# Hybrid layer: convolution, pooling, differential-attention and Conformer branches, then gated feed-forward

A Trainium2 kernel in Tile, and a series of changes to it. Each change is traced through the code, then its result is given.

The kernel streams its weights in chunks of eight 128-column units; each chunk is split into `hi` and `lo` halves, and `mm3` makes three matmuls per unit into a PSUM tile of the tag `bank`, which has eight slots. A counter, `state["unit"]`, drives an event list: `at` and `after` queue functions, and `unit` adds `width` to the counter and then runs each event that has come due before it returns the weights. Squares of the input collect in `total`, `input_norm` and `spread_norm` turn them into `rs`, and four branches (gated Conformer convolution, short convolution, pooling, differential attention) are projected, gated and merged before the output projection and a gated feed-forward. Attention runs as events between projections: `scores` leads to `values`, `values` to `weighted`, and `weighted` to `head_out`, which writes `od`. Tile orders all engines from the reads and writes of each tile; most short-lived SBUF tiles share the ten slots of the tag `tmp`.

## The inputs

The reference program's inputs, by name, type and shape:

~~~text
x: float32 [1, 512, 1024]
mix_norm: float32 [1, 1024]
w_in: float32 [1, 1024, 8704]
sc_conv: float32 [1, 3, 512]
sc_out: float32 [1, 512, 1024]
pool_w: float32 [1, 4, 128, 256]
pool_scale: float32 [1, 1024]
conf_conv: float32 [1, 31, 512]
conf_conv_b: float32 [1, 512]
conf_ln_g: float32 [1, 512]
conf_ln_b: float32 [1, 512]
conf_out: float32 [1, 512, 1024]
q_norm: float32 [1, 64]
k_norm: float32 [1, 64]
lambda_q1: float32 [1, 64]
lambda_k1: float32 [1, 64]
lambda_q2: float32 [1, 64]
lambda_k2: float32 [1, 64]
diff_subln: float32 [1, 128]
diff_out: float32 [1, 512, 1024]
w_o: float32 [1, 1024, 1024]
ffn_norm: float32 [1, 1024]
ffn_up: float32 [1, 1024, 5632]
ffn_conv: float32 [1, 3, 5632]
ffn_down: float32 [1, 2816, 1024]
~~~

## The kernel

This version passes the check below.

~~~python
import math
from contextlib import ExitStack
import concourse.bass as bass
import concourse.tile as tile
from concourse import mybir
from concourse._compat import with_exitstack
from concourse.masks import make_identity
F32 = mybir.dt.float32
F32R = mybir.dt.float32r
AF = mybir.ActivationFunctionType
ALU = mybir.AluOpType
AX = mybir.AxisListType
P = 128
T = 512
D = 1024
KD = D // P
HEADS = 4
HD = 64
DFF = 2816
NP = DFF // P
WINDOWS = (2, 4, 8, 16)
CK = 31
EPS = 1e-6
LAM_INIT = 0.8 - 0.6 * math.exp(0.0)
CW = 1024
TW = T + 16
GW = T + CK - 1
MID = 35
LEAD = 96
TAIL = 120
UPC = CW // P
AHEAD = 2
STEP = 13
TAP0 = 32
TAP1 = 560
VLAG = 8
OLAG = 8
WARM = 8
START = 2
PIECES = 4
PLAG = 8
NLAG = 11
ALAG = 6
HP = 0
RLAG = 6
QLAG = 24
MANUAL = []
LAG = 20
NEG = -1.0e30
COLS = {}
_n = 0
for _name, _w in (
    ("mix_norm", 8), ("ffn_norm", 8), ("sc_conv", 12), ("conf_conv", 4 * CK), ("conf_b", 4),
    ("ln_g", 4), ("ln_b", 4), ("pool_scale", 8), ("q_norm", 1), ("k_norm", 1), ("subln", 1),
    ("lam", 4 * HD), ("ffn_conv", 3 * 2 * NP),
):
    COLS[_name] = _n
    _n += _w
NCOLS = _n
NG = 16
@with_exitstack
def hybrid_layer_kernel(ctx: ExitStack, tc: tile.TileContext, xT: bass.AP, w: bass.AP, cols: bass.AP, out: bass.AP):
    nc = tc.nc
    const = ctx.enter_context(tc.tile_pool(name="const", bufs=1))
    big = ctx.enter_context(tc.tile_pool(name="big", bufs=1))
    wp = ctx.enter_context(tc.tile_pool(name="wp", bufs=3))
    mid = ctx.enter_context(tc.tile_pool(name="mid", bufs=MID))
    tmp = ctx.enter_context(tc.tile_pool(name="tmp", bufs=10))
    wide = ctx.enter_context(tc.tile_pool(name="wide", bufs=4))
    sm = ctx.enter_context(tc.tile_pool(name="sm", bufs=4))
    psum = ctx.enter_context(tc.tile_pool(name="psum", bufs=8, space=bass.MemoryType.PSUM))
    def bank(name):
        return psum.tile([P, T], F32, tag="bank", name=name)
    def t2(name, dt=F32):
        return tmp.tile([P, TW], dt, tag="tmp", name=name)[:, :T]
    def m2(name, dt=F32R):
        return mid.tile([P, T], dt, tag="mid", name=name)
    def padded(name, n, pool=tmp, tag="tmp", width=TW):
        t = pool.tile([P, width], F32, tag=tag, name=name)
        nc.gpsimd.memset(t[:, :n], 0.0)
        return t
    chunks = []
    n_chunks = w.shape[0]
    early = []
    def fetch(c, pieces=1):
        raw = wp.tile([P, CW], F32, tag="raw", name=f"wr{c}", bufs=2)
        for i in range(pieces):
            s = slice(i * CW // pieces, (i + 1) * CW // pieces)
            nc.sync.dma_start(raw[:, s], w[c][:, s])
        return raw
    def load_chunk(pieces=1):
        c = len(chunks)
        raw = early.pop(0) if early else fetch(c)
        hi = wp.tile([P, CW], F32R, tag="whi", name=f"wh{c}", bufs=3)
        lo = wp.tile([P, CW], F32R, tag="wlo", name=f"wl{c}", bufs=3)
        with tc.high_priority(HP):
            for i in range(pieces):
                s = slice(i * CW // pieces, (i + 1) * CW // pieces)
                nc.scalar.copy(hi[:, s], raw[:, s])
                nc.vector.tensor_tensor(out=lo[:, s], in0=raw[:, s], in1=hi[:, s].bitcast(F32), op=ALU.subtract)
        chunks.append((hi, lo))
    events = []
    state = {"unit": 0}
    def at(u, f):
        events.append((u, len(events), f))
        events.sort(key=lambda e: e[:2])
    def after(d, f):
        at(state["unit"] + d, f)
    def unit(width=1):
        u = state["unit"]
        state["unit"] += width
        while events and events[0][0] <= u:
            events.pop(0)[2]()
        c, o = divmod(u, UPC)
        while len(chunks) <= min(c + AHEAD, n_chunks - 1):
            load_chunk()
        s = slice(o * P, (o + width) * P)
        return chunks[c][0][:, s], chunks[c][1][:, s]
    def mm3(ps, a, b, start, stop):
        nc.tensor.matmul(ps, a[0], b[0], start=start, stop=False)
        nc.tensor.matmul(ps, a[0], b[1], start=False, stop=False)
        nc.tensor.matmul(ps, a[1], b[0], start=False, stop=stop)
    def project(ps, act):
        n = len(act)
        for k in range(n):
            mm3(ps, unit(), act[k], k == 0, k == n - 1)
    def project_pair(names, act):
        n = len(act)
        pss = [bank(x) for x in names]
        ws = [[] for _ in names]
        for i, ps in enumerate(pss):
            for k in range(n):
                ws[i].append(unit())
                if k < n - 1:
                    mm3(ps, ws[i][k], act[k], k == 0, False)
        for i, ps in enumerate(pss):
            mm3(ps, ws[i][n - 1], act[n - 1], n == 1, True)
        return pss
    def split(src, name, scale=None, dst=None):
        hi, lo = dst or (m2(name + "h"), m2(name + "l"))
        if scale is None:
            nc.scalar.copy(hi, src)
            nc.vector.tensor_tensor(out=lo, in0=src, in1=hi.bitcast(F32), op=ALU.subtract)
        else:
            nc.scalar.activation(hi, src, AF.Copy, scale=scale)
            nc.vector.scalar_tensor_tensor(
                out=lo, in0=src, scalar=scale, in1=hi.bitcast(F32), op0=ALU.mult, op1=ALU.subtract)
        return hi, lo
    def tsplit(src, name):
        return split(src, name, dst=(t2(name + "h", F32R), t2(name + "l", F32R)))
    gains = const.tile([P, LEAD], F32, name="gains")[:, :NG]
    ones32 = const.tile([P, P], F32, name="ones32")
    ones = const.tile([P, P], F32R, name="ones")
    ident = const.tile([P, P], F32, name="ident")
    total = const.tile([P, T], F32, name="total")
    mask = const.tile([P, T], F32, name="mask")
    rs = const.tile([P, T], F32, name="rs")
    colt = const.tile([P, NCOLS - NG], F32, name="colt")
    def col(name, i=0, n=1):
        o = COLS[name] + i
        return gains[:, o:o + n] if o < NG else colt[:, o - NG:o - NG + n]
    nc.gpsimd.memset(ones32, 1.0)
    nc.scalar.copy(ones, ones32)
    xin = [big.tile([P, 4, T], F32, tag=f"od{i}", name=f"xin{i}") for i in range(2)]
    hs = big.tile([P, KD, 2, T], F32R, name="hs")
    at_ = [big.tile([P, 4, T], F32R, name=f"at{i}") for i in range(2)]
    xt = [xin[k // 4][:, k % 4, :] for k in range(KD)]
    raw = []
    def raw_in(k):
        raw.append(split(xt[k], f"raw{k}", scale=col("mix_norm", k)))
    nc.sync.dma_start(xt[0], xT[0])
    nc.sync.dma_start(gains, cols[:, :NG])
    early.append(fetch(0, 2))
    nc.sync.dma_start(xt[1], xT[1])
    early.append(fetch(1))
    nc.sync.dma_start(xin[0][:, 2:4, :], xT[2:4].rearrange("k p t -> p k t"))
    nc.sync.dma_start(xin[1], xT[4:8].rearrange("k p t -> p k t"))
    zeros = t2("zeros", F32R)
    nc.vector.memset(zeros.bitcast(F32), 0.0)
    warm = psum.tile([P, T], F32, tag="bank", name="warm")
    for i in range(WARM):
        nc.tensor.matmul(warm, zeros[:, :P], zeros, start=True, stop=True)
    def add_square(total, src, first, name, eng=None):
        q = total if first else t2(name)
        nc.scalar.activation(q, src, AF.Square)
        if not first:
            (eng or nc.vector).tensor_tensor(out=total, in0=total, in1=q, op=ALU.add)
    with tc.manual_schedule(engines={mybir.EngineType.Activation, mybir.EngineType.DVE}):
        raw_in(0)
        load_chunk(PIECES)
        raw_in(1)
        load_chunk(2)
        for k in range(2):
            add_square(total, xt[k], k == 0, f"sq{k}", nc.gpsimd)
    nc.sync.dma_start(colt, cols[:, NG:])
    if MANUAL:
        ctx.enter_context(tc.manual_schedule(engines={getattr(mybir.EngineType, e) for e in MANUAL}))
    epsc = const.tile([P, 1], F32, name="epsc")
    nc.gpsimd.memset(epsc, EPS)
    make_identity(nc, ident)
    nc.gpsimd.memset(mask, 0.0)
    nc.gpsimd.affine_select(
        out=mask[:, T - P:], in_=mask[:, T - P:], pattern=[[-1, P]], base=0, channel_multiplier=1,
        compare_op=ALU.is_ge, fill=NEG)
    inv = const.tile([P, 16], F32, name="inv")
    for i in range(15):
        nc.gpsimd.memset(inv[:, i:i + 1], 1.0 / (i + 1))
    half = const.tile([P, 32 + TAIL], F32, name="half")[:, :32]
    nc.gpsimd.memset(half, -0.5)
    def rsqrt(ps, scale, dst, name):
        v = t2(name + "v")
        nc.scalar.activation(v, ps, AF.Identity, scale=scale, bias=epsc)
        s = t2(name + "s")
        nc.scalar.activation(s, v, AF.Ln)
        nc.scalar.activation(dst, s, AF.Exp, scale=-0.5)
        nc.vector.tensor_tensor(out=s, in0=dst, in1=dst, op=ALU.mult)
        nc.vector.scalar_tensor_tensor(out=s, in0=s, scalar=-0.5, in1=v, op0=ALU.mult, op1=ALU.mult)
        nc.vector.scalar_tensor_tensor(out=dst, in0=s, scalar=1.5, in1=dst, op0=ALU.add, op1=ALU.mult)
        return dst
    def rsqrt_small(sums, scale, n, name):
        v = sm.tile([P, 32], F32, tag="rv", name=f"{name}v")
        nc.vector.tensor_scalar(out=v[:, :n], in0=sums, scalar1=scale, scalar2=EPS, op0=ALU.mult, op1=ALU.add)
        r = sm.tile([P, 32], F32, tag="rr", name=f"{name}r")
        nc.gpsimd.tensor_tensor(out=r[:, :n], in0=v[:, :n], in1=half[:, :n], op=ALU.pow)
        return r
    def colsum(total, name):
        a = tsplit(total, name)
        ps = bank(name)
        nc.tensor.matmul(ps, ones, a[0], start=True, stop=False)
        nc.tensor.matmul(ps, ones, a[1], start=False, stop=True)
        return ps
    rsT = const.tile([P, 4], F32, name="rsT")
    rs2T = const.tile([P, 4], F32, name="rs2T")
    glus = [padded(f"glu{j}", CK - 1, wide, "wide", GW) for j in range(4)]
    def conf_glu(j, pa, pg):
        g = t2(f"g{j}")
        nc.vector.tensor_tensor(out=g, in0=pg, in1=rs, op=ALU.mult)
        nc.scalar.activation(g, g, AF.Sigmoid)
        nc.vector.tensor_tensor(out=g, in0=g, in1=rs, op=ALU.mult)
        nc.vector.tensor_tensor(out=glus[j][:, CK - 1:], in0=pa, in1=g, op=ALU.mult)
    first = [bank(f"ca{i}") for i in range(4)]
    def input_norm():
        ps = bank("ss1")
        for t in range(4):
            nc.tensor.matmul(ps[:, t:t + 1], total[:, t * P:(t + 1) * P], ones32[:, :1], start=True, stop=True)
        r = rsqrt_small(ps[:, :4], 1.0 / D, 4, "r1")
        nc.vector.tensor_copy(rsT, r[:, :4])
        nc.vector.scalar_tensor_tensor(
            out=rs2T, in0=rsT, scalar=1.0 / HD, in1=rsT, op0=ALU.mult, op1=ALU.mult)
        after(RLAG, spread_norm)
    def spread_norm():
        pb = bank("rsb")
        for t in range(4):
            nc.tensor.matmul(
                pb[:, t * P:(t + 1) * P], rsT[:, t:t + 1].broadcast_to([P, P]), ident, start=True, stop=True)
        nc.scalar.copy(rs, pb)
        conf_glu(0, *first[:2])
        conf_glu(1, *first[2:])
    for k in range(KD):
        if k >= 2:
            raw_in(k)
            add_square(total, xt[k], k == 0, f"sq{k}", nc.gpsimd)
        for ps in first:
            mm3(ps, unit(), raw[k], k == 0, k == KD - 1)
    input_norm()
    h = []
    def norm(k):
        t = t2(f"hn{k}")
        nc.vector.scalar_tensor_tensor(
            out=t, in0=xt[k], scalar=col("mix_norm", k), in1=rs, op0=ALU.mult, op1=ALU.mult)
        h.append(split(t, f"h{k}", dst=(hs[:, k, 0, :], hs[:, k, 1, :])))
    for j in range(2, 4):
        pa, pg = bank(f"pa{j}"), bank(f"pg{j}")
        project(pa, raw)
        project(pg, raw)
        conf_glu(j, pa, pg)
    for k in range(KD):
        after(NLAG * k, lambda k=k: norm(k))
    acc31 = [None] * 4
    def tap(j, i):
        wc = col("conf_conv", j * CK + i)
        if i == 0:
            acc31[j] = m2(f"cacc{j}", F32)
            nc.vector.tensor_scalar(
                out=acc31[j], in0=glus[j][:, :T], scalar1=wc, scalar2=col("conf_b", j), op0=ALU.mult, op1=ALU.add)
        else:
            nc.vector.scalar_tensor_tensor(
                out=acc31[j], in0=glus[j][:, i:i + T], scalar=wc, in1=acc31[j], op0=ALU.mult, op1=ALU.add)
    def time_major(name):
        pss = [bank(f"{name}{t}") for t in range(4)]
        for k in range(KD):
            wk = unit(4)
            for t in range(4):
                a = (raw[k][0][:, t * P:(t + 1) * P], raw[k][1][:, t * P:(t + 1) * P])
                mm3(pss[t], a, wk, k == 0, k == KD - 1)
        return pss
    def grouped(a):
        return a.rearrange("p (g d) -> p g d", d=HD)
    def qk_norm(name, pss):
        rows = []
        for t in range(4):
            q = t2(f"{name}q{t}")
            nc.scalar.activation(q, pss[t], AF.Square)
            sums = sm.tile([P, 8], F32, tag="sums", name=f"{name}ss{t}")
            nc.vector.tensor_reduce(out=sums, in_=grouped(q), op=ALU.add, axis=AX.X)
            nc.vector.tensor_scalar(
                out=sums, in0=sums, scalar1=rs2T[:, t:t + 1], scalar2=EPS, op0=ALU.mult, op1=ALU.add)
            nc.gpsimd.tensor_tensor(out=sums, in0=sums, in1=half[:, :8], op=ALU.pow)
            rows.append(sums)
        def apply(t):
            n = m2(f"{name}n{t}", F32)
            nc.vector.scalar_tensor_tensor(
                out=grouped(n), in0=grouped(pss[t]), scalar=rsT[:, t:t + 1],
                in1=rows[t].unsqueeze(2).broadcast_to([P, 8, HD]), op0=ALU.mult, op1=ALU.mult)
            rows[t] = n
        for t in range(4):
            after(ALAG + 2 * t, lambda t=t: apply(t))
        return rows
    def qk_heads(name, rows, gain):
        heads = []
        for i in range(HEADS):
            pt = bank(f"{name}T{i}")
            for t in range(4):
                nc.tensor.transpose(pt[:, t * P:(t + 1) * P], rows[t][:, i * P:(i + 1) * P], ident)
            heads.append(split(pt, f"{name}h{i}", scale=gain))
        return heads
    qg = const.tile([P, 1], F32, name="qg")
    nc.vector.tensor_scalar(out=qg, in0=col("q_norm"), scalar1=HD ** -0.5, scalar2=None, op0=ALU.mult)
    og = const.tile([P, 1], F32, name="og")
    nc.vector.tensor_scalar(out=og, in0=col("subln"), scalar1=1.0 - LAM_INIT, scalar2=None, op0=ALU.mult)
    lamt = t2("lamt")[:, :2 * HD].rearrange("p (a d) -> p a d", d=HD)
    lv = col("lam", 0, 4 * HD).rearrange("p (a d) -> p a d", d=HD)
    for i in range(2):
        nc.vector.tensor_tensor(out=lamt[:, i, :], in0=lv[:, 2 * i, :], in1=lv[:, 2 * i + 1, :], op=ALU.mult)
    lam2 = sm.tile([P, 2], F32, tag="lam2", name="lam2")
    nc.vector.tensor_reduce(out=lam2, in_=lamt, op=ALU.add, axis=AX.X)
    lam = const.tile([P, 1], F32, name="lamc")
    taps = [(j, i) for j in range(4) for i in range(CK)]
    u1, u2 = state["unit"] + TAP0, state["unit"] + TAP1
    for n, (j, i) in enumerate(taps):
        at(u1 + (u2 - u1) * n // len(taps), lambda j=j, i=i: tap(j, i))
    qrows = qk_norm("q", time_major("q"))
    qT, kT = [], []
    after(QLAG, lambda: qT.extend(qk_heads("q", qrows, qg)))
    krows = qk_norm("k", time_major("k"))
    after(QLAG, lambda: kT.extend(qk_heads("k", krows, col("k_norm"))))
    vps = time_major("v")
    od = [big.tile([P, HEADS, T], F32R, tag=f"od{i}", name=f"od{i}") for i in range(2)]
    v = [split(vps[t], f"v{t}", scale=rsT[:, t:t + 1]) for t in range(4)]
    nc.scalar.activation(lam2, lam2, AF.Exp)
    nc.vector.tensor_tensor(out=lam, in0=lam2[:, 0:1], in1=lam2[:, 1:2], op=ALU.subtract)
    nc.vector.tensor_scalar(out=lam, in0=lam, scalar1=LAM_INIT, scalar2=None, op0=ALU.add)
    def scores(i, hd):
        n = (i + 1) * P
        qs = slice(i * P, n)
        sc = [bank(f"sc{i}{hd}{m}") for m in range(2)]
        for a, b, s0, s1 in ((0, 0, True, False), (0, 1, False, False), (1, 0, False, True)):
            for m in range(2):
                r = slice(m * HD, (m + 1) * HD)
                nc.tensor.matmul(sc[m][:, :n], qT[hd][a][r, qs], kT[hd][b][r, :n], start=s0, stop=s1)
        st = sm.tile([P, 4], F32, tag="st", name=f"st{i}{hd}")
        ps = []
        for m in range(2):
            p = t2(f"p{i}{hd}{m}")
            nc.vector.tensor_tensor_reduce(
                out=p[:, :n], in0=sc[m][:, :n], in1=mask[:, T - n:], scale=-1.0, scalar=-NEG, op0=ALU.add, op1=ALU.min,
                accum_out=st[:, m:m + 1])
            nc.scalar.activation(
                p[:, :n], p[:, :n], AF.Exp, bias=st[:, m:m + 1], scale=-1.0, accum_out=st[:, 2 + m:3 + m])
            ps.append(p)
        nc.vector.reciprocal(st[:, 2:4], st[:, 2:4])
        nc.vector.tensor_tensor(out=st[:, 3:4], in0=st[:, 3:4], in1=lam, op=ALU.mult)
        nc.scalar.activation(ps[1][:, :n], ps[1][:, :n], AF.Copy, scale=st[:, 3:4])
        nc.vector.scalar_tensor_tensor(
            out=ps[0][:, :n], in0=ps[0][:, :n], scalar=st[:, 2:3], in1=ps[1][:, :n],
            op0=ALU.mult, op1=ALU.subtract)
        after(LAG, lambda: values(i, hd, ps[0]))
    def values(i, hd, a):
        n = (i + 1) * P
        pt = bank(f"aT{i}{hd}")
        for j in range(i + 1):
            js = slice(j * P, (j + 1) * P)
            nc.tensor.transpose(pt[:, js], a[:, js], ident)
        split(pt[:, :n].rearrange("p (j q) -> p j q", q=P), "",
              dst=tuple(x[:, :i + 1, i * P:n] for x in at_))
        if i == 3:
            after(VLAG, lambda: weighted(hd))
    def weighted(hd):
        po = bank(f"o{hd}")
        vs = slice(hd * P, (hd + 1) * P)
        for j in range(4):
            q = slice(j * P, T)
            mm3(po[:, q], (v[j][0][:, vs], v[j][1][:, vs]), (at_[0][:, j, q], at_[1][:, j, q]), j == 0, j == 3)
        q = t2(f"oq{hd}")
        nc.scalar.activation(q, po, AF.Square)
        a = tsplit(q, f"oq{hd}")
        after(OLAG, lambda: head_out(hd, po, a))
    def head_out(hd, po, a):
        ps = bank(f"os{hd}")
        nc.tensor.matmul(ps, ones, a[0], start=True, stop=False)
        nc.tensor.matmul(ps, ones, a[1], start=False, stop=True)
        r = rsqrt(ps, 1.0 / P, t2(f"or{hd}"), f"or{hd}")
        nc.vector.scalar_tensor_tensor(out=r, in0=po, scalar=og, in1=r, op0=ALU.mult, op1=ALU.mult)
        split(r, "", dst=(od[0][:, hd, :], od[1][:, hd, :]))
    u0 = state["unit"] + START
    for n in range(16):
        at(u0 + STEP * n, lambda n=n: scores(n % 4, n // 4))
    ysc = []
    def sc_in(j):
        pc = bank(f"c{j}")
        project(pc, h)
        c = t2(f"cs{j}")
        nc.scalar.copy(c, pc)
        px = bank(f"x{j}")
        project(px, h)
        u = padded(f"u{j}", 2)
        nc.vector.tensor_tensor(out=u[:, 2:2 + T], in0=px, in1=c, op=ALU.mult)
        nc.scalar.activation(c, u[:, 2:2 + T], AF.Copy, scale=col("sc_conv", j * 3 + 2))
        for i in (1, 0):
            nc.vector.scalar_tensor_tensor(
                out=c, in0=u[:, i:i + T], scalar=col("sc_conv", j * 3 + i), in1=c, op0=ALU.mult, op1=ALU.add)
        pb = bank(f"b{j}")
        project(pb, h)
        nc.vector.tensor_tensor(out=c, in0=pb, in1=c, op=ALU.mult)
        ysc.append(split(c, f"ysc{j}"))
    ypool = []
    def pool_in(g):
        win = WINDOWS[g]
        pp = bank(f"pi{g}")
        project(pp, h)
        x = padded(f"px{g}", 16)
        nc.scalar.copy(x[:, 16:16 + T], pp)
        cur, w2 = x, 1
        while w2 < win:
            nxt = tmp.tile([P, TW], F32, tag="tmp", name=f"ps{g}_{w2}")
            lo = 2 * w2 - 1
            nc.gpsimd.tensor_tensor(
                out=nxt[:, lo:16 + T], in0=cur[:, lo:16 + T], in1=cur[:, lo - w2:16 + T - w2], op=ALU.add)
            cur, w2 = nxt, 2 * w2
        after(PLAG, lambda: pool_out(g, win, x, cur))
    def pool_out(g, win, x, cur):
        o = t2(f"po{g}")
        nc.vector.scalar_tensor_tensor(
            out=o, in0=cur[:, 16:16 + T], scalar=1.0 / win, in1=x[:, 16:16 + T], op0=ALU.mult, op1=ALU.subtract)
        n = win - 1
        e = sm.tile([P, 16], F32, tag="edge", name=f"pe{g}")
        nc.vector.tensor_tensor(out=e[:, :n], in0=cur[:, 16:16 + n], in1=inv[:, :n], op=ALU.mult)
        nc.vector.tensor_tensor(out=o[:, :n], in0=e[:, :n], in1=x[:, 16:16 + n], op=ALU.subtract)
        ypool.append(split(o, f"yp{g}"))
    for j in range(4):
        sc_in(j)
    for g in range(4):
        pool_in(g)
    acc = [None] * KD
    merged = []
    def gate(m, name, keep=False):
        pg = bank(f"gt{name}{m}")
        project(pg, h)
        g = m2(f"sg{name}{m}", F32) if keep else t2(f"sg{name}{m}")
        nc.scalar.activation(g, pg, AF.Sigmoid)
        return g
    def merge(m, py, g, scale=None, first=False, last=False):
        o = m2(f"acc{m}", F32) if first else g
        if scale is None:
            nc.vector.tensor_tensor(out=o, in0=py, in1=g, op=ALU.mult)
        else:
            nc.vector.scalar_tensor_tensor(out=o, in0=py, scalar=scale, in1=g, op0=ALU.mult, op1=ALU.mult)
        if first:
            acc[m] = o
        else:
            nc.vector.tensor_tensor(out=acc[m], in0=acc[m], in1=o, op=ALU.add)
        if last:
            merged.append(split(acc[m], f"mg{m}"))
    def mixed(m, name, act):
        py = bank(f"y{name}{m}")
        project(py, act)
        return py
    for m in range(KD):
        py = mixed(m, "s", ysc)
        merge(m, py, gate(m, "s"), first=True)
    for m in range(KD):
        py = mixed(m, "p", [ypool[m // 2]])
        merge(m, py, gate(m, "p"), scale=col("pool_scale", m))
    ydiff = [(od[0][:, i, :], od[1][:, i, :]) for i in range(HEADS)]
    for m in range(KD):
        py = mixed(m, "d", ydiff)
        merge(m, py, gate(m, "d"))
    yconf = []
    gates = []
    def norm_mean():
        t = t2("cm")
        nc.vector.tensor_tensor(out=t, in0=acc31[0], in1=acc31[1], op=ALU.add)
        for j in (2, 3):
            nc.vector.tensor_tensor(out=t, in0=t, in1=acc31[j], op=ALU.add)
        mu = colsum(t, "mu")
        for j in range(4):
            nc.vector.scalar_tensor_tensor(
                out=acc31[j], in0=mu, scalar=-1.0 / 512, in1=acc31[j], op0=ALU.mult, op1=ALU.add)
            add_square(total, acc31[j], j == 0, f"cv{j}")
    def norm_out():
        rl = rsqrt(colsum(total, "var"), 1.0 / 512, t2("rl"), "rl")
        for j in range(4):
            a = acc31[j]
            nc.vector.tensor_tensor(out=a, in0=a, in1=rl, op=ALU.mult)
            nc.scalar.activation(a, a, AF.Silu, scale=col("ln_g", j), bias=col("ln_b", j))
            yconf.append(split(a, f"yc{j}"))
    for m in range(KD):
        if m == 2:
            while events:
                events.pop(0)[2]()
            norm_mean()
        if m == 4:
            norm_out()
        gates.append(gate(m, "c", True))
    for m in range(KD):
        merge(m, mixed(m, "c", yconf), gates[m], last=True)
    x1 = []
    for m in range(KD):
        x1.append(wide.tile([P, GW], F32, tag="wide", name=f"x1{m}")[:, :T] if m < 4 else m2(f"x1{m}", F32))
        nc.sync.dma_start(x1[m], xT[m])
    x2 = []
    def wo_out(m, ps):
        nc.vector.tensor_tensor(out=x1[m], in0=ps, in1=x1[m], op=ALU.add)
        x2.append(split(x1[m], f"x2{m}", scale=col("ffn_norm", m), dst=(hs[:, m, 0, :], hs[:, m, 1, :])))
        add_square(total, x1[m], m == 0, f"sr{m}")
    pss = project_pair(["wo0", "wo1"], merged)
    for m in range(2):
        wo_out(m, pss[m])
    for m in range(2, KD):
        ps = bank(f"wo{m}")
        project(ps, merged)
        wo_out(m, ps)
    acts = []
    def ffn_conv(ps, p, half):
        u = padded(f"f{p}{half}", 2)
        nc.vector.tensor_tensor(out=u[:, 2:2 + T], in0=ps, in1=rs, op=ALU.mult)
        c = t2(f"fc{p}{half}")
        o = (half * NP + p) * 3
        nc.scalar.activation(c, u[:, 2:2 + T], AF.Copy, scale=col("ffn_conv", o + 2))
        for i in (1, 0):
            nc.vector.scalar_tensor_tensor(
                out=c, in0=u[:, i:i + T], scalar=col("ffn_conv", o + i), in1=c, op0=ALU.mult, op1=ALU.add)
        return c
    for p in range(NP):
        if p == 0:
            pss = project_pair(["fg0", "fu0"], x2)
            rsqrt(colsum(total, "ss2"), 1.0 / D, rs, "r2")
        else:
            pss = [bank(f"fg{p}"), bank(f"fu{p}")]
            for ps in pss:
                project(ps, x2)
        g = ffn_conv(pss[0], p, 0)
        nc.scalar.activation(g, g, AF.Silu)
        u = ffn_conv(pss[1], p, 1)
        nc.vector.tensor_tensor(out=g, in0=g, in1=u, op=ALU.mult)
        home = od if p < 4 else at_ if p < 8 else None
        dst = home and (home[0][:, p % 4, :], home[1][:, p % 4, :])
        acts.append(split(g, f"a{p}", dst=dst))
    for m in range(KD):
        ps = bank(f"dn{m}")
        project(ps, acts)
        o = t2(f"out{m}")
        for c in (slice(0, T),) if m < KD - 1 else (slice(0, T // 2), slice(T // 2, T)):
            nc.vector.tensor_tensor(out=o[:, c], in0=ps[:, c], in1=x1[m][:, c], op=ALU.add)
            nc.sync.dma_start(out[m][:, c], o[:, c])
def _layout(x, mix_norm, w_in, sc_conv, sc_out, pool_w, pool_scale, conf_conv, conf_conv_b, conf_ln_g, conf_ln_b,
            conf_out, q_norm, k_norm, lambda_q1, lambda_k1, lambda_q2, lambda_k2, diff_subln, diff_out, w_o,
            ffn_norm, ffn_up, ffn_conv, ffn_down):
    import numpy as np
    f = np.float32
    xT = np.ascontiguousarray(np.asarray(x, f)[0].T.reshape(KD, P, T))
    def blocks(a):
        a = np.asarray(a, f)
        return a.reshape(a.shape[0] // P, P, a.shape[1] // P, P)
    w_in = np.asarray(w_in, f)[0]
    win = blocks(w_in)
    so, co, do, wo = (blocks(np.asarray(a, f)[0]) for a in (sc_out, conf_out, diff_out, w_o))
    up, dn = blocks(np.asarray(ffn_up, f)[0]), blocks(np.asarray(ffn_down, f)[0])
    pw = np.asarray(pool_w, f)[0]
    parts = []
    def tile_of(b, m):
        parts.extend(b[k, :, m, :] for k in range(b.shape[0]))
    for k in range(KD):
        parts.extend(win[k, :, m, :] for m in (16, 20, 17, 21))
    for j in range(2, 4):
        tile_of(win, 16 + j)
        tile_of(win, 20 + j)
    for c0 in (3072, 3584, 4096):
        parts.extend(w_in[k * P:(k + 1) * P, c0:c0 + 512] for k in range(KD))
    for j in range(4):
        for base in (4, 8, 0):
            tile_of(win, base + j)
    for g in range(4):
        tile_of(win, 12 + g)
    for br, outs in ((0, so), (1, None), (3, do), (2, None)):
        for m in range(KD):
            if br == 2:
                tile_of(win, 36 + br * 8 + m)
                continue
            if outs is None:
                parts.append(pw[m // 2][:, (m % 2) * P:(m % 2 + 1) * P])
            else:
                tile_of(outs, m)
            tile_of(win, 36 + br * 8 + m)
    for m in range(KD):
        tile_of(co, m)
    for m in range(KD):
        tile_of(wo, m)
    for p in range(NP):
        tile_of(up, p)
        tile_of(up, NP + p)
    for m in range(KD):
        tile_of(dn, m)
    stream = np.concatenate(parts, axis=1)
    w = np.ascontiguousarray(stream.reshape(P, -1, CW).transpose(1, 0, 2))
    def chan(v):
        v = np.asarray(v, f)
        return v.reshape(-1, P).T
    def taps(c):
        c = np.asarray(c, f)[0]
        return c.reshape(c.shape[0], -1, P).transpose(2, 1, 0).reshape(P, -1)
    def twice(v):
        v = np.asarray(v, f)[0]
        return np.concatenate([v, v])[:, None]
    lam = np.concatenate([np.asarray(a, f)[0] for a in (lambda_q1, lambda_k1, lambda_q2, lambda_k2)])
    cols = np.concatenate([
        chan(mix_norm), chan(ffn_norm), taps(sc_conv), taps(conf_conv), chan(conf_conv_b), chan(conf_ln_g),
        chan(conf_ln_b), chan(pool_scale), twice(q_norm), twice(k_norm), chan(diff_subln),
        np.broadcast_to(lam, (P, lam.size)), taps(ffn_conv)], axis=1)
    return {"xT": xT, "w": w, "cols": np.ascontiguousarray(cols)}
def kernel(**inputs):
    import numpy as np
    import concourse.bacc as bacc
    from concourse.bass_utils import run_bass_kernel_spmd
    arrays = _layout(**inputs)
    nc = bacc.Bacc("TRN2", target_bir_lowering=False, num_devices=1)
    args = [
        nc.dram_tensor(n, a.shape, mybir.dt.from_np(a.dtype), kind="ExternalInput").ap() for n, a in arrays.items()]
    args.append(nc.dram_tensor("outT", (KD, P, T), F32, kind="ExternalOutput").ap())
    with tile.TileContext(nc) as tc:
        hybrid_layer_kernel(tc, *args)
    r = run_bass_kernel_spmd(nc, [arrays], core_ids=[0])
    o = np.asarray(r.results[0]["outT"])
    return np.ascontiguousarray(o.reshape(D, T).T)[None]
~~~

## The check

Each version is built for the chip and then run in the instruction-level simulator with its race detector on. The run must end, and the outputs must be finite and agree with the reference within bounds. A version can fail by a data race (a PSUM bank conflict among them), a semaphore race, a deadlock, NaN or inf, wrong values, a read of memory that it has not written, or a refusal by the build. The simulator fills memory that was never written with NaN and refuses most reads of bytes that still belong to an earlier tile. Tile gives a tile its slot at its first write; tiles of one tag take their slots in the order in which the code first writes them, while other ready work may be reordered; a deadlock over slots is found when the kernel is built.

## Change 1, to the kernel above

~~~diff
--- before.py
+++ after.py
@@ -34,7 +34,7 @@
 TAP0 = 32
 TAP1 = 560
 VLAG = 8
-OLAG = 8
+OLAG = 13
 WARM = 8
 START = 2
 PIECES = 4
~~~

This change raises `OLAG` from 8 to 13, so `head_out` is queued five units later after `weighted`. Two things are to be checked: whether the ten `tmp` slots suffice in code order while the `tsplit` halves of `oq{hd}` wait for `head_out`, and whether the eight PSUM `bank` slots suffice while `po` is held for the longer span.

The `scores` events stand at units 162 + 13n. An `after(d, ...)` inside an event at unit u lands at u + 1 + d, because `unit` adds `width` first. For `hd` 1 the fourth `scores` is at 253, `values` at 274, `weighted` at 283 and `head_out` at 297, so both `tsplit` halves stay live across `pool_in`. The fullest point lies between units 287 and 288. `x` and `cur` of `g` 2, the kept `p` of unit 279 and the two halves make five, and `pool_in(3)` adds `x`, `cur` and `nxt`. Eight of ten `tmp` slots are taken.

`po` is held 14 units, and `weighted` comes every 52, so one `po` is live at a time. At unit 344 `py`, `pg`, `po` and two score tiles are live: five of eight banks. At 297 `head_out` adds its `ps` to `py`, `pg` and `po`, which makes four. The last `head_out` falls at unit 401, and `ydiff` is first read at unit 456.

Verdict: it passes the check.

Result: the version passed the check.

## Change 2, to the kernel above

This one passes the check and is taken as given; some later changes start from it.

~~~diff
--- before.py
+++ after.py
@@ -42,6 +42,8 @@
 NLAG = 11
 ALAG = 6
 HP = 0
+SQ0 = 8
+SQS = 4
 RLAG = 6
 QLAG = 24
 MANUAL = []
~~~

## Change 3, on top of change 2

~~~diff
--- before.py
+++ after.py
@@ -192,8 +192,6 @@
         load_chunk(PIECES)
         raw_in(1)
         load_chunk(2)
-        for k in range(2):
-            add_square(total, xt[k], k == 0, f"sq{k}", nc.gpsimd)
     nc.sync.dma_start(colt, cols[:, NG:])
     if MANUAL:
         ctx.enter_context(tc.manual_schedule(engines={getattr(mybir.EngineType, e) for e in MANUAL}))
@@ -352,14 +350,21 @@
     nc.scalar.activation(lam2, lam2, AF.Exp)
     nc.vector.tensor_tensor(out=lam, in0=lam2[:, 0:1], in1=lam2[:, 1:2], op=ALU.subtract)
     nc.vector.tensor_scalar(out=lam, in0=lam, scalar1=LAM_INIT, scalar2=None, op0=ALU.add)
-    def scores(i, hd):
+    def scores(*pair):
+        banks = [[bank(f"sc{i}{hd}{m}") for m in range(2)] for i, hd in pair]
+        for (i, hd), sc in zip(pair, banks):
+            score_matmuls(i, hd, sc)
+        for (i, hd), sc in zip(pair, banks):
+            softmax(i, hd, sc)
+    def score_matmuls(i, hd, sc):
         n = (i + 1) * P
         qs = slice(i * P, n)
-        sc = [bank(f"sc{i}{hd}{m}") for m in range(2)]
         for a, b, s0, s1 in ((0, 0, True, False), (0, 1, False, False), (1, 0, False, True)):
             for m in range(2):
                 r = slice(m * HD, (m + 1) * HD)
                 nc.tensor.matmul(sc[m][:, :n], qT[hd][a][r, qs], kT[hd][b][r, :n], start=s0, stop=s1)
+    def softmax(i, hd, sc):
+        n = (i + 1) * P
         st = sm.tile([P, 4], F32, tag="st", name=f"st{i}{hd}")
         ps = []
         for m in range(2):
@@ -405,8 +410,8 @@
         nc.vector.scalar_tensor_tensor(out=r, in0=po, scalar=og, in1=r, op0=ALU.mult, op1=ALU.mult)
         split(r, "", dst=(od[0][:, hd, :], od[1][:, hd, :]))
     u0 = state["unit"] + START
-    for n in range(16):
-        at(u0 + STEP * n, lambda n=n: scores(n % 4, n // 4))
+    for n in range(8):
+        at(u0 + 2 * STEP * n, lambda n=n: scores((2 * n % 4, n // 2), (2 * n % 4 + 1, n // 2)))
     ysc = []
     def sc_in(j):
         pc = bank(f"c{j}")
~~~

This change removes the two `add_square` calls from the manual-schedule block and issues `scores` in pairs, with matmuls and `softmax` in separate functions. Two things are to be checked: whether `total` holds the squares of `xt[0]` and `xt[1]` before the loop adds to it, and whether the eight `bank` slots can hold four score tiles beside the other live PSUM tiles.

`total` is a `const` tile. The manual-schedule block now holds only `raw_in` and `load_chunk`, which write `mid` and `wp` tiles. The first line that touches `total` is therefore in the unit loop, under `if k >= 2:`, with `k` equal to 2. There the argument `k == 0` is False, so `q = total if first else t2(name)` takes a fresh `tmp` tile and the `AF.Square` activation writes only `q`. The next instruction, `tensor_tensor(out=total, in0=total, in1=q, op=ALU.add)` on `nc.gpsimd`, reads `total` before any instruction has written it. The one call on the input with `first` True belonged to `k` 0, in the deleted lines. The squares of `xt[0]` and `xt[1]` are lost as well.

The banks hold. A pair writes four score tiles before `softmax` reads them. At unit 318, inside the gate of `m` 2, `py` and `pg` are live beside them, which is six of eight. The read of `total` comes long before that, at `k` 2 of the first loop.

Verdict: it reads memory that it has not written, or goes out of bounds.

Result: the version read memory that it had not written, or went out of bounds.

~~~text
RuntimeError: Attempt to read data for sbuf tensor total_83 (id: 10) accessed memory that's uninitialized
~~~

## Change 4, on top of change 2

This one passes the check and is taken as given; a later change starts from it.

~~~diff
--- before.py
+++ after.py
@@ -42,7 +42,7 @@
 NLAG = 11
 ALAG = 6
 HP = 0
-SQ0 = 8
+SQ0 = 12
 SQS = 4
 RLAG = 6
 QLAG = 24
~~~

## Change 5, on top of change 4

~~~diff
--- before.py
+++ after.py
@@ -192,8 +192,6 @@
         load_chunk(PIECES)
         raw_in(1)
         load_chunk(2)
-        for k in range(2):
-            add_square(total, xt[k], k == 0, f"sq{k}", nc.gpsimd)
     nc.sync.dma_start(colt, cols[:, NG:])
     if MANUAL:
         ctx.enter_context(tc.manual_schedule(engines={getattr(mybir.EngineType, e) for e in MANUAL}))
@@ -259,12 +257,13 @@
         conf_glu(0, *first[:2])
         conf_glu(1, *first[2:])
     for k in range(KD):
+        at(SQ0 + SQS * k, lambda k=k: add_square(total, xt[k], k == 0, f"sq{k}"))
+    at(SQ0 + SQS * KD, input_norm)
+    for k in range(KD):
         if k >= 2:
             raw_in(k)
-            add_square(total, xt[k], k == 0, f"sq{k}", nc.gpsimd)
         for ps in first:
             mm3(ps, unit(), raw[k], k == 0, k == KD - 1)
-    input_norm()
     h = []
     def norm(k):
         t = t2(f"hn{k}")
@@ -352,14 +351,21 @@
     nc.scalar.activation(lam2, lam2, AF.Exp)
     nc.vector.tensor_tensor(out=lam, in0=lam2[:, 0:1], in1=lam2[:, 1:2], op=ALU.subtract)
     nc.vector.tensor_scalar(out=lam, in0=lam, scalar1=LAM_INIT, scalar2=None, op0=ALU.add)
-    def scores(i, hd):
+    def scores(*pair):
+        banks = [[bank(f"sc{i}{hd}{m}") for m in range(2)] for i, hd in pair]
+        for (i, hd), sc in zip(pair, banks):
+            score_matmuls(i, hd, sc)
+        for (i, hd), sc in zip(pair, banks):
+            softmax(i, hd, sc)
+    def score_matmuls(i, hd, sc):
         n = (i + 1) * P
         qs = slice(i * P, n)
-        sc = [bank(f"sc{i}{hd}{m}") for m in range(2)]
         for a, b, s0, s1 in ((0, 0, True, False), (0, 1, False, False), (1, 0, False, True)):
             for m in range(2):
                 r = slice(m * HD, (m + 1) * HD)
                 nc.tensor.matmul(sc[m][:, :n], qT[hd][a][r, qs], kT[hd][b][r, :n], start=s0, stop=s1)
+    def softmax(i, hd, sc):
+        n = (i + 1) * P
         st = sm.tile([P, 4], F32, tag="st", name=f"st{i}{hd}")
         ps = []
         for m in range(2):
@@ -405,8 +411,8 @@
         nc.vector.scalar_tensor_tensor(out=r, in0=po, scalar=og, in1=r, op0=ALU.mult, op1=ALU.mult)
         split(r, "", dst=(od[0][:, hd, :], od[1][:, hd, :]))
     u0 = state["unit"] + START
-    for n in range(16):
-        at(u0 + STEP * n, lambda n=n: scores(n % 4, n // 4))
+    for n in range(8):
+        at(u0 + 2 * STEP * n, lambda n=n: scores((2 * n % 4, n // 2), (2 * n % 4 + 1, n // 2)))
     ysc = []
     def sc_in(j):
         pc = bank(f"c{j}")
~~~

This change queues all eight `add_square` calls on the input and `input_norm` as unit events based on `SQ0 = 12`, and issues `scores` in pairs with a separate `softmax`. Two things are to be checked: whether `spread_norm` writes `rs` in code order before `conf_glu(2, ...)` reads it, and whether the `bank` and `tmp` slots suffice for a pair's four score tiles and four `p` tiles.

With `SQ0 = 12` and `SQS = 4` the squares are events at units 12, 16, up to 40, and `input_norm` is the event at 12 + 32 = 44. `unit` adds `width` before it runs events, so `state["unit"]` is 45 inside `input_norm`, and `after(RLAG, spread_norm)` queues 45 + 6 = 51. The first loop uses units 0 to 31. For `j` 2, `project(pa, raw)` uses 32 to 39 and `project(pg, raw)` uses 40 to 47. `conf_glu(j, pa, pg)` follows in code directly after unit 47. Its first instruction takes `in1=rs`, while `nc.scalar.copy(rs, pb)` in `spread_norm` waits for unit 51, in the projections of `j` 3. `rs` has no earlier writer, so `conf_glu` multiplies by bytes that were never written.

The slots suffice. A pair holds four score tiles beside `py` and `pg`, six of eight banks. Of its four `p` tiles three are live together, since each `ps[1]` ends inside its own `softmax`; with the pool tiles and `oq{hd}` halves `tmp` reaches nine.

Verdict: it reads memory that it has not written, or goes out of bounds.

Result: the version read memory that it had not written, or went out of bounds.

~~~text
RuntimeError: Attempt to read data for sbuf tensor rs_85 (id: 12) accessed memory that's uninitialized
~~~

## Change 6, on top of change 2

~~~diff
--- before.py
+++ after.py
@@ -34,7 +34,7 @@
 TAP0 = 32
 TAP1 = 560
 VLAG = 8
-OLAG = 8
+OLAG = 13
 WARM = 8
 START = 2
 PIECES = 4
@@ -192,8 +192,6 @@
         load_chunk(PIECES)
         raw_in(1)
         load_chunk(2)
-        for k in range(2):
-            add_square(total, xt[k], k == 0, f"sq{k}", nc.gpsimd)
     nc.sync.dma_start(colt, cols[:, NG:])
     if MANUAL:
         ctx.enter_context(tc.manual_schedule(engines={getattr(mybir.EngineType, e) for e in MANUAL}))
@@ -259,12 +257,13 @@
         conf_glu(0, *first[:2])
         conf_glu(1, *first[2:])
     for k in range(KD):
+        at(SQ0 + SQS * k, lambda k=k: add_square(total, xt[k], k == 0, f"sq{k}"))
+    at(SQ0 + SQS * KD, input_norm)
+    for k in range(KD):
         if k >= 2:
             raw_in(k)
-            add_square(total, xt[k], k == 0, f"sq{k}", nc.gpsimd)
         for ps in first:
             mm3(ps, unit(), raw[k], k == 0, k == KD - 1)
-    input_norm()
     h = []
     def norm(k):
         t = t2(f"hn{k}")
@@ -352,14 +351,21 @@
     nc.scalar.activation(lam2, lam2, AF.Exp)
     nc.vector.tensor_tensor(out=lam, in0=lam2[:, 0:1], in1=lam2[:, 1:2], op=ALU.subtract)
     nc.vector.tensor_scalar(out=lam, in0=lam, scalar1=LAM_INIT, scalar2=None, op0=ALU.add)
-    def scores(i, hd):
+    def scores(*pair):
+        banks = [[bank(f"sc{i}{hd}{m}") for m in range(2)] for i, hd in pair]
+        for (i, hd), sc in zip(pair, banks):
+            score_matmuls(i, hd, sc)
+        for (i, hd), sc in zip(pair, banks):
+            softmax(i, hd, sc)
+    def score_matmuls(i, hd, sc):
         n = (i + 1) * P
         qs = slice(i * P, n)
-        sc = [bank(f"sc{i}{hd}{m}") for m in range(2)]
         for a, b, s0, s1 in ((0, 0, True, False), (0, 1, False, False), (1, 0, False, True)):
             for m in range(2):
                 r = slice(m * HD, (m + 1) * HD)
                 nc.tensor.matmul(sc[m][:, :n], qT[hd][a][r, qs], kT[hd][b][r, :n], start=s0, stop=s1)
+    def softmax(i, hd, sc):
+        n = (i + 1) * P
         st = sm.tile([P, 4], F32, tag="st", name=f"st{i}{hd}")
         ps = []
         for m in range(2):
@@ -405,8 +411,8 @@
         nc.vector.scalar_tensor_tensor(out=r, in0=po, scalar=og, in1=r, op0=ALU.mult, op1=ALU.mult)
         split(r, "", dst=(od[0][:, hd, :], od[1][:, hd, :]))
     u0 = state["unit"] + START
-    for n in range(16):
-        at(u0 + STEP * n, lambda n=n: scores(n % 4, n // 4))
+    for n in range(8):
+        at(u0 + 2 * STEP * n, lambda n=n: scores((2 * n % 4, n // 2), (2 * n % 4 + 1, n // 2)))
     ysc = []
     def sc_in(j):
         pc = bank(f"c{j}")
~~~

This change queues `add_square` and `input_norm` as unit events from `SQ0 = 8`, issues `scores` in pairs, and raises `OLAG` to 13. Two things are to be checked: whether `spread_norm` writes `rs` in code order before `conf_glu(2, ...)` reads it, and whether the ten `tmp` slots suffice while paired `p` tiles, `pool_in` tiles and the `oq{hd}` halves are live.

The squares are events at units 8, 12, up to 36, the first of them writing `total` whole, and `input_norm` is the event at 40. Inside it `state["unit"]` is 41, so `after(RLAG, spread_norm)` queues unit 47. For `j` 2 the projections use units 32 to 47, and `unit` runs events with `events[0][0] <= u` before it returns. `nc.scalar.copy(rs, pb)` therefore stands in code before the last product of `pg`, and `conf_glu(2, ...)` reads `rs` after it.

Pairs of `scores` fall at 162 + 26n. The pair of unit 266 keeps two `p` tiles until `values` at 287. `weighted` for `hd` 1 is at 270 and its `head_out` at 284, so two halves live between. Between units 271 and 272, `x` and `cur` of `g` 0 make six, and `pool_in(1)` adds `x`, `cur` and `nxt`: nine. Between 279 and 280, the tiles of `g` 1 and `pool_in(2)` again make nine. Each `pool_out` releases three after its own `o`, so ten slots suffice. No `po` is live when a pair runs, so its four score tiles beside `py` and `pg` make six of eight banks; at 47 the four tiles of `first`, `pa`, `pg` and `pb` make seven.

Verdict: it passes the check.

Result: the version passed the check.

## Change 7, on top of change 6

~~~diff
--- before.py
+++ after.py
@@ -34,7 +34,7 @@
 TAP0 = 32
 TAP1 = 560
 VLAG = 8
-OLAG = 13
+OLAG = 8
 WARM = 8
 START = 2
 PIECES = 4
~~~

This change returns `OLAG` from 13 to 8 in the version with paired `scores` and event-driven squares, so `head_out` is queued five units earlier. Two things are to be checked: whether the ten `tmp` slots suffice in code order for the tiles live around `head_out` and `pool_in`, and whether `spread_norm` writes `rs` before `conf_glu(2, ...)` reads it.

The pair of `scores` at unit 266 keeps one `p` tile per member until `values` at 287. `weighted` for `hd` 1 runs at 270, and `after(OLAG, ...)` inside it lands at 271 + 8 = 279. Between units 271 and 272 two `p` tiles, two halves, and `x` and `cur` of `g` 0 are live; `pool_in(1)` adds `x`, `cur` and `nxt`, which makes nine. At 272 `pool_out` adds `o` to eight, nine again, then frees three. At 279 the two `ones` matmuls of `head_out` read the halves before `rsqrt` first writes its three tiles, so four others plus three make seven. `pool_in(2)` then finds four live and adds three. Ten slots are enough at each point.

`input_norm` is the event at 8 + 32 = 40, where `state["unit"]` is already 41, so `spread_norm` stands at 47. Unit 47 is the last unit of `project(pg, raw)` for `j` 2, and `conf_glu(j, pa, pg)` comes after it in code. `rs` is written first.

Verdict: it passes the check.

Result: the version passed the check.

## Change 8, on top of change 6

~~~diff
--- before.py
+++ after.py
@@ -34,7 +34,7 @@
 TAP0 = 32
 TAP1 = 560
 VLAG = 8
-OLAG = 13
+OLAG = 8
 WARM = 8
 START = 2
 PIECES = 4
@@ -192,6 +192,8 @@
         load_chunk(PIECES)
         raw_in(1)
         load_chunk(2)
+        for k in range(2):
+            add_square(total, xt[k], k == 0, f"sq{k}", nc.gpsimd)
     nc.sync.dma_start(colt, cols[:, NG:])
     if MANUAL:
         ctx.enter_context(tc.manual_schedule(engines={getattr(mybir.EngineType, e) for e in MANUAL}))
~~~

This change returns `OLAG` to 8 and puts back the two `add_square` calls in the manual-schedule block, while the queued `add_square` events remain. Two things are to be checked: whether `total` holds each of the eight squares exactly once when `input_norm` reads it, and whether the ten `tmp` slots suffice in code order around `head_out` and `pool_in`.

In the manual-schedule block `k` 0 writes `total` by `AF.Square`, and `k` 1 adds its square on `nc.gpsimd`. At unit 8 the queued event for `k` 0 has `first` True, so `q = total`, and the activation overwrites all 512 columns with the square of `xt[0]`; Tile orders this write after the earlier add to the same tile. The events at 12, 16, up to 36 add `k` 1 to 7 once each. `input_norm` at unit 40 reads eight squares, each counted once.

For `hd` 1 `weighted` is at unit 270 and `head_out` at 279. Between 271 and 272 two `p` tiles of the pair at 266, two halves, and `x` and `cur` of `g` 0 are live, and `pool_in(1)` adds three: nine of ten. At 279 `head_out` reads the halves first and then writes three tiles beside four, seven in all. `spread_norm` falls at 47, before `conf_glu(2, ...)` reads `rs`.

Verdict: it passes the check.

Result: the version passed the check.

## Change 9, on top of change 2

~~~diff
--- before.py
+++ after.py
@@ -192,8 +192,6 @@
         load_chunk(PIECES)
         raw_in(1)
         load_chunk(2)
-        for k in range(2):
-            add_square(total, xt[k], k == 0, f"sq{k}", nc.gpsimd)
     nc.sync.dma_start(colt, cols[:, NG:])
     if MANUAL:
         ctx.enter_context(tc.manual_schedule(engines={getattr(mybir.EngineType, e) for e in MANUAL}))
@@ -259,12 +257,13 @@
         conf_glu(0, *first[:2])
         conf_glu(1, *first[2:])
     for k in range(KD):
+        at(SQ0 + SQS * k, lambda k=k: add_square(total, xt[k], k == 0, f"sq{k}"))
+    at(SQ0 + SQS * KD, input_norm)
+    for k in range(KD):
         if k >= 2:
             raw_in(k)
-            add_square(total, xt[k], k == 0, f"sq{k}", nc.gpsimd)
         for ps in first:
             mm3(ps, unit(), raw[k], k == 0, k == KD - 1)
-    input_norm()
     h = []
     def norm(k):
         t = t2(f"hn{k}")
@@ -360,6 +359,8 @@
             for m in range(2):
                 r = slice(m * HD, (m + 1) * HD)
                 nc.tensor.matmul(sc[m][:, :n], qT[hd][a][r, qs], kT[hd][b][r, :n], start=s0, stop=s1)
+    def softmax(i, hd, sc):
+        n = (i + 1) * P
         st = sm.tile([P, 4], F32, tag="st", name=f"st{i}{hd}")
         ps = []
         for m in range(2):
~~~

This change queues the `add_square` calls and `input_norm` as unit events, and inserts a `def softmax(i, hd, sc)` header after the matmuls of `scores`. Two things are to be checked: whether `softmax` is called for every `(i, hd)`, so that `values`, `weighted` and `head_out` write `od` before `ydiff` is read, and whether `rs` is written before `conf_glu(2, ...)` reads it.

The new `def softmax(i, hd, sc):` stands at the indentation of `def scores(i, hd):`, so the body of `scores` ends with its matmul loop. The sixteen events call `scores(n % 4, n // 4)`, which fills two banks and returns; the only line that names `softmax` is its `def`. Inside that body stands `after(LAG, lambda: values(i, hd, ps[0]))`, and `values` queues `weighted`, which queues `head_out`, whose `split` targets `od`. The chain never starts.

The tiles `od{i}` share the tag `od{i}` and its one slot in `big` with `xin{i}`. At unit 456 `project(py, ydiff)` reads `od[0][:, 0, :]` as `b[0]` of `mm3`, with no write to `od` before it. The slot still belongs to the input tile, so the read is refused, and a chip would multiply input rows in place of attention output.

`rs` holds: `input_norm` at unit 40 queues `spread_norm` for 47, the last unit before `conf_glu(2, ...)`.

Verdict: it reads memory that it has not written, or goes out of bounds.

Result: the version read memory that it had not written, or went out of bounds.

~~~text
RuntimeError: Attempt to read data for sbuf tensor od0_1078 (id: 178) accessed memory that's potentially conflicting with
  - xin0_89 (line 166, id: 14)
~~~

## Change 10, to the kernel above

~~~diff
--- before.py
+++ after.py
@@ -358,6 +358,8 @@
             for m in range(2):
                 r = slice(m * HD, (m + 1) * HD)
                 nc.tensor.matmul(sc[m][:, :n], qT[hd][a][r, qs], kT[hd][b][r, :n], start=s0, stop=s1)
+    def softmax(i, hd, sc):
+        n = (i + 1) * P
         st = sm.tile([P, 4], F32, tag="st", name=f"st{i}{hd}")
         ps = []
         for m in range(2):
~~~

This change inserts a `def softmax(i, hd, sc)` header and its own `n` after the matmuls of `scores`, so the lines below become that function's body. Two things are to be checked: whether `softmax` is called with `sc` for every `(i, hd)`, and whether `at_` and `od` are written before `weighted` and the `ydiff` projections read them.

The sixteen queued lambdas call `scores(n % 4, n // 4)`. With the new header at the indentation of `scores`, that function now makes two `bank` tiles, issues six matmuls and ends. The lines from `st = sm.tile(...)` on belong to `softmax`, and the file names `softmax` only at its `def`. So the `sc` tiles are written and nothing reads them.

`after(LAG, lambda: values(i, hd, ps[0]))` is in the `softmax` body, so `values` never writes `at_`, `weighted` is never queued to read it, and `head_out`, which holds `split(r, "", dst=(od[0][:, hd, :], od[1][:, hd, :]))`, never runs. The branch `"d"` starts at unit 160 + 96 + 32 + 96 + 72 = 456. There `project(py, ydiff)` takes `od[0][:, 0, :]` as the first moving operand. `od0` shares one slot of `big` with `xin0` through the tag `od{i}`, and the slot passes only at a first write. The read meets bytes that still belong to the input tile; on a chip the values would be wrong as well.

Verdict: it reads memory that it has not written, or goes out of bounds.

Result: the version read memory that it had not written, or went out of bounds.

~~~text
RuntimeError: Attempt to read data for sbuf tensor od0_1078 (id: 178) accessed memory that's potentially conflicting with
  - xin0_89 (line 164, id: 14)
~~~
